# A change to a kernel

A Trainium2 kernel in Tile. Each change is traced through the code before it is run; then its result is given, and at the end why.

## The inputs

From the reference program:

~~~python
D_MODEL = 1024
BATCH = 1
SEQ = 1024
DEPTH = 2
DEC_BATCH = 8
DEC_SEQ = 8
PAST_LEN = 256
PAGE_SIZE = 128
N_A_LAYERS = DEPTH // 2
N_B_LAYERS = DEPTH - N_A_LAYERS
SSM_GROUP = 16
N_GROUPS = D_MODEL // SSM_GROUP
SSM_STATE = 64
SSM_CHUNK = 128
DT_MIN = 1e-3
DT_MAX = 1e-1
N_HEADS = 8
HEAD_DIM = 64
V_DIM = 2 * HEAD_DIM
QK_WIDTH = N_HEADS * 2 * HEAD_DIM
V_WIDTH = N_HEADS * V_DIM
D_FF = 2816
CONV_W = 3
Q_BLOCK = 128
NORM_EPS = 1e-6
kernel_name = 'yoco_s5_diffattn_convffn_step'
~~~

The reference program's inputs, by name, type and shape:

~~~text
x_prompt: float32 [1, 1024, 1024]
x_sample: float32 [8, 8, 1024]
state_ssm_re: float32 [1, 8, 64, 64]
state_ssm_im: float32 [1, 8, 64, 64]
state_conv: float32 [2, 8, 2, 5632]
cache_k: float32 [20, 128, 8, 128]
cache_v: float32 [20, 128, 8, 128]
page_table: int32 [8, 2]
a_pre_g: float32 [1, 1024]
a_post_g: float32 [1, 1024]
ssm_lam_re: float32 [1, 64, 64]
ssm_lam_im: float32 [1, 64, 64]
ssm_log_dt: float32 [1, 64]
ssm_b_re: float32 [1, 64, 64, 16]
ssm_b_im: float32 [1, 64, 64, 16]
ssm_c_re: float32 [1, 64, 16, 64]
ssm_c_im: float32 [1, 64, 16, 64]
ssm_d: float32 [1, 1024]
glu_w: float32 [1, 1024, 2048]
kv_norm_g: float32 [1024]
w_k: float32 [1024, 1024]
w_v: float32 [1024, 1024]
b_pre_g: float32 [1, 1024]
b_post_g: float32 [1, 1024]
w_q: float32 [1, 1024, 1024]
lam_q1: float32 [1, 64]
lam_k1: float32 [1, 64]
lam_q2: float32 [1, 64]
lam_k2: float32 [1, 64]
sub_g: float32 [1, 128]
w_o: float32 [1, 1024, 1024]
f_pre_g: float32 [2, 1024]
f_post_g: float32 [2, 1024]
w_up: float32 [2, 1024, 5632]
conv_w: float32 [2, 3, 5632]
conv_b: float32 [2, 5632]
w_down: float32 [2, 2816, 1024]
~~~

## The kernel

This version passes the check below. Parts that the changes do not touch are left out, as marked.

~~~python
import math
from contextlib import ExitStack
import concourse.bass as bass
import concourse.tile as tile
from concourse import mybir
from concourse.bass import ds, ts
from concourse.masks import make_identity
from concourse._compat import with_exitstack
F32 = mybir.dt.float32
BF16 = mybir.dt.bfloat16
F32R = mybir.dt.float32r
I32 = mybir.dt.int32
AF = mybir.ActivationFunctionType
ALU = mybir.AluOpType
AX = mybir.AxisListType
PSUM = bass.MemoryType.PSUM
DRAM = bass.MemoryType.DRAM
P = 128
D = 1024
KT = D // P
SEQ = 1024
NB = 8
NQ = 8
TS = NB * NQ
T = SEQ + TS
NTT = SEQ // P
G = 64
C = 16
S = 64
L = 8
NCH = SEQ // L
NU = NCH + NB
FF = 2816
F2 = 2 * FF
NF = FF // P
NH = 8
HD = 64
VD = 128
PAST = 256
EPS = 1e-6
LAM_INIT = 0.8 - 0.6 * math.exp(-0.3 * 1)
MAGIC = 12582912.0
RSQ_MAGIC = float(0x5F3759DF - (1 << 22) - (1 << 30))
TWO_PI = 6.283185
HALF_PI = 1.5707963
TG = SEQ + 10 * NB
def bc(ap, axis, n):
    a = ap.unsqueeze(axis)
    shp = list(a.shape)
    shp[axis] = n
    return a.broadcast_to(shp)
def consts():
    import numpy as np
    r = np.arange(P)
    h, j, q = r // 16, (r // 8) % 2, r % 8
    rows = np.stack([8.0 * 2.0 ** -(h + 1.0), q, j == 0, j == 1], axis=1).astype(np.float32)
    sel = ((h * NQ + q)[:, None] == np.arange(NH * NQ)[None, :]).astype(np.float32)
    return {"c_rows": rows, "c_sel": sel}
@with_exitstack
def trunk_kernel(ctx, tc, I, O):
    nc = tc.nc
    V = nc.vector
    A = nc.scalar
    PE = nc.tensor
    GP = nc.gpsimd
    uid = [0]
    def nm(s):
        uid[0] += 1
        return f"{s}_{uid[0]}"
    cpool = ctx.enter_context(tc.tile_pool(name="cpool", bufs=1))
    pspool = ctx.enter_context(tc.tile_pool(name="pspool", bufs=1, space=PSUM))
    dpool = ctx.enter_context(tc.tile_pool(name="dpool", bufs=1, space=DRAM))
    xpool = ctx.enter_context(tc.tile_pool(name="xpool", bufs=1, side="right"))
    def psum(tag="mm"):
        return pspool.tile([P, 512], F32, tag=tag, name=nm(tag), bufs=5 if tag == "mm" else 3)
    def psum_t():
        return psum("tr")
    def ctile(shape, tag, dtype=F32):
        return cpool.tile(shape, dtype, tag=tag, name=tag)
# ... lines 80 to 83 left out
    x1d = dpool.tile([T, D], F32, tag="x1d", name="x1d")
    zsd = dpool.tile([24, 96, P], F32, tag="zsd", name="zsd")
    def flat(t, n=512):
        return t[:, 0:n]
    def rstd_from(pool, ss, n, parts, tag, n_mean=D, bufs=None, pre=None):
        kw = {"bufs": bufs} if bufs else {}
        v = pool.tile([P, n], F32, tag=tag + "v", name=nm("rv"), **kw)
        s = pool.tile([P, n], F32, tag=tag + "s", name=nm("rs"), **kw)
        r = pool.tile([P, n], F32, tag=tag + "r", name=nm("rr"), **kw)
# ... lines 93 to 106 left out
    xh = xpool.tile([P, KT, T], F32R, tag="xT_hi", name="xT_hi")
    xl = xpool.tile([P, KT, T], F32R, tag="xT_lo", name="xT_lo")
    def split_evac(hi_ap, lo_ap, ps_ap, scale=None):
        if scale is None:
            A.copy(hi_ap, ps_ap)
            V.tensor_tensor(lo_ap, ps_ap, hi_ap.bitcast(F32), ALU.subtract)
        else:
            A.mul(hi_ap, ps_ap, scale)
            V.scalar_tensor_tensor(lo_ap, ps_ap, scale, hi_ap.bitcast(F32), op0=ALU.mult, op1=ALU.subtract)
    def pexp(pool, out, x, shape, tag):
        def pt(shp, t, dtype=F32):
            return pool.tile(shp, dtype, tag=t, name=nm(t))
# ... lines 119 to 124 left out
        V.tensor_scalar(n, xc, 1.4426950408889634, MAGIC, op0=ALU.mult, op1=ALU.add)
        V.tensor_scalar(n, n, MAGIC, None, op0=ALU.subtract)
# ... lines 127 to 131 left out
        V.tensor_scalar(p2, n, 127.0, 8388608.0, op0=ALU.add, op1=ALU.mult)
        V.scalar_tensor_tensor(out, q, 1.0, p2.bitcast(F32), op0=ALU.add, op1=ALU.mult)
    def s5(then):
        with ExitStack() as c5:
            c5l = ExitStack()
            small = c5.enter_context(tc.tile_pool(name="s5small", bufs=1, side="right"))
            keep = c5l.enter_context(tc.tile_pool(name="s5keep", bufs=1))
            def kt_(shape, tag):
                return (keep if tag in ("Dt", "Yt") else small).tile(shape, F32, tag=tag, name=tag)
            xp = I["x_prompt"][0].rearrange("(k j) d -> k j d", j=L)
            xq = I["x_sample"]
            xsd = dpool.tile([TS, D], F32, tag="xsd", name="xsd")
            def smp(w):
                gw = P // NB * C
                return xsd[:, w * gw : (w + 1) * gw].rearrange("(b j) (g c) -> g b j c", j=L, c=C)
# ... lines 147 to 153 left out
            PH = kt_([P, 4, 8], "PH")
# ... lines 155 to 161 left out
            with tc.tile_pool(name="s5prep", bufs=1, reuse_waits="tile") as pr:
                def pt(shape, tag, dtype=F32):
                    return pr.tile(shape, dtype, tag=tag, name=tag)
# ... lines 165 to 179 left out
                xj = [pr.tile([P, D], F32, tag="xj", name=nm("xj"), bufs=4) for _ in range(4)]
# ... lines 181 to 191 left out
                for j in range(L):
                    if j >= 4:
                        xj.append(pr.tile([P, D], F32, tag="xj", name=nm("xj"), bufs=4))
# ... lines 195 to 246 left out
                R = pt([G, 10, S], "R")
# ... lines 248 to 284 left out
                NT = pt([G, 4, L, 2, S], "NT")
# ... lines 286 to 304 left out
                EX = pt([G, 4, 2, S], "EX")
# ... lines 306 to 362 left out
            bp = c5l.enter_context(tc.tile_pool(name="s5blk", bufs=2, reuse_waits="tile"))
            up = c5l.enter_context(tc.tile_pool(name="s5unit", bufs=2, reuse_waits="tile"))
            BG = 8
            NBK = G // BG
            NE = NCH + 1
# ... lines 368 to 370 left out
            def bt_(tag, bufs=None):
                return bp.tile([P, BG, P], F32, tag=tag, name=nm(tag), **({"bufs": bufs} if bufs else {}))
            M1s = [bt_(f"M1{i}", 1) for i in range(2)]
            Rs = [up.tile([P, 3, NE], F32, tag=f"R{i}", name=f"R{i}", bufs=1) for i in range(3)]
# ... lines 375 to 406 left out
            def load(b):
                zk = bp.tile([P, L, P], F32, tag="zk", name=nm("zk"), bufs=3)
                nc.sync.dma_start(zk, xp[:, :, b * P : (b + 1) * P])
                blocks[b] = [zk]
            def scale(b):
                xg = bt_("xg")
                zk = blocks[b][0]
                blocks[b].append(xg)
                for j in range(L):
                    A.mul(v4(xg)[:, :, j], zk[:, j].rearrange("p (g c) -> p g c", c=C), rs[:, j : j + 1])
                    if j % 4 == 3:
                        yield
            def tables(b):
                gs = slice(b * BG, (b + 1) * BG)
                def tb(w):
                    return Dt[:, w, :, gs].rearrange("p j g -> p g j").unsqueeze(3).broadcast_to([P, BG, L, C])
                def yb(w):
                    return Yt[:, w, gs].unsqueeze(2).broadcast_to([P, BG, L, C])
# ... lines 425 to 440 left out
            def lags(b):
# ... lines 442 to 451 left out
                dd = bp.tile([C, BG, C], F32, tag="dd", name=nm("dd"), bufs=1)
# ... lines 453 to 457 left out
            def ut(tag, w=P, bufs=2):
                return up.tile([P, 3, w], F32, tag=tag, name=nm(tag), bufs=bufs)
# ... lines 460 to 479 left out
            def states(k):
                b, u0, nu = units[k]
                U, M2, za = live[k]
                ps, pw = psum(), psum()
                for i in range(nu):
                    PE.matmul(ps[:, i * NU : (i + 1) * NU], M2[:, i, 0:P], U[:, i], start=True, stop=True)
                for i in range(nu):
                    PE.matmul(pw[:, i * P : (i + 1) * P], M2[:, i, 64 : 64 + P], U[:, i, NB:NU], start=True, stop=True)
                live[k] = U, za, ps, pw
            def factors(k):
                g0, nu = units[k][0] * BG + units[k][1], units[k][2]
                A.copy(Rs[k % 3][:, 0:nu, 1:NCH], bc(r8[:, g0 : g0 + nu], 2, NCH - 1))
            def scan(k):
                b, u0, nu = units[k]
                U, za, ps, pw = live[k]
                R = Rs[k % 3]
# ... lines 496 to 506 left out
                E = ut("E", NE)
# ... lines 508 to 533 left out
            def gelu(k):
                b, u0, nu = units[k]
                zk, ps = blocks[b][0], live.pop(k)
                A.activation(zk[:, :, u0 * C : (u0 + nu) * C].rearrange("p t (u c) -> p u t c", c=C),
                             ps[:, 0 : nu * P].rearrange("p (u t c) -> p u t c", t=L, c=C),
                             AF.Gelu_apprx_tanh)
                zs = up.tile([P, P], F32, tag="zs", name=nm("zs"))
                A.activation(zs[0 : 32 * nu], ps[0 : 32 * nu, 3 * P : 4 * P], AF.Gelu_apprx_tanh)
                nc.sync.dma_start(zsd[k, 0 : 32 * nu], zs[0 : 32 * nu])
            def z_out(b):
                zk = blocks.pop(b)[0]
                pz = [psum_t(), psum()]
                for jh in range(2):
# ... lines 547 to 559 left out
            with tc.manual_schedule():
                def run(*gs):
                    for g in gs:
                        next(g, None)
# ... lines 564 to 575 left out
                for k in range(-1, nun):
                    b, i = k // 3, k % 3
                    if k + 2 < nun:
                        turn(k + 2)
                    zo = z_out(b - 1) if i == b % 2 and b > 0 else iter(())
                    run(zo)
                    if k >= 0:
                        out(k)
                    if i == 1 and b + 1 < NBK:
                        lag = lags(b + 1)
                        run(lag)
# ... lines 587 to 593 left out
                    if k + 2 < nun:
                        factors(k + 2)
                    if i == b % 2 and b > 0 and b + 2 < NBK:
                        load(b + 2)
                    if i == 1 and b + 1 < NBK:
                        run(lag)
                        if b + 2 < NBK:
                            tab = tables(b + 2)
                            run(tab)
                            if b % 2 == 0:
                                ang = angles(b // 2 + 1)
                                run(ang)
                    if i == 2 and b + 2 < NBK:
                        sca = scale(b + 2)
                        run(sca, tab)
                        if b % 2 == 0:
                            run(ang)
                    if i == 0 and b + 1 < NBK:
                        run(sca, tab)
                for _ in z_out(NBK - 1):
# ... lines 614 to 621 left out
            wim = ps[0:G, S:P]
            q = slice(0, G)
            V.tensor_tensor(fs[:, 0], wre, lf[q, 0], ALU.mult)
            V.tensor_tensor(ft[:, 0], wim, lf[q, 1], ALU.mult)
# ... lines 626 to 637 left out
            lre = bc(l4[:, 0], 1, 4)
            lim = bc(l4[:, 1], 1, 4)
            V.tensor_tensor(gs_[:, 0], pv[:, :, 0], lre, ALU.mult)
            V.tensor_tensor(gt_[:, 0], pv[:, :, 1], lim, ALU.mult)
            V.tensor_tensor(gs_[:, 1], pv[:, :, 0], lim, ALU.mult)
            V.tensor_tensor(gt_[:, 1], pv[:, :, 1], lre, ALU.mult)
            V.tensor_tensor(gs_[:, 0], gs_[:, 0], gt_[:, 0], ALU.subtract)
            V.tensor_tensor(gs_[:, 1], gs_[:, 1], gt_[:, 1], ALU.add)
            for s, o in enumerate(("ssm_re_sample", "ssm_im_sample")):
                nc.sync.dma_start(O[o][0].rearrange("(q b) g p -> (b g) q p", b=2), gs_[:, s])
    wstack = ExitStack()
    pools = {}
    ORDER = [NTT] + list(range(NTT))
    ORDER_U = [0, 3, 1, 4, 2, 5, 6, NTT, 7]
    ORDER_O = [NTT, 0, 3, 1, 4, 2, 5, 6, 7]
    def open_w():
        pools["w"] = wstack.enter_context(tc.tile_pool(name="wpool", bufs=1, reuse_waits="tile"))
    def open_dense():
        if "w" not in pools:
            open_w()
        pools["ph"] = wstack.enter_context(tc.tile_pool(name="phase", bufs=1, reuse_waits="tile"))
    def close_dense():
        wstack.close()
        pools.clear()
    NWX = 11
    def wslot(name, dtype=F32):
        c = pools["wc"] = (pools.get("wc", -1) + 1) % NWX
        return pools["w"].tile([P, 1024], dtype, tag=f"wx{c}", name=nm(name), bufs=1)
    def load_w(parts, gains=None):
        wp = pools["w"]
        raw = wp.tile([P, 1024], F32, tag="raw", name=nm("raw"), bufs=2)
        hi, lo = wslot("whi", F32R), wslot("wlo", F32R)
        for view, src in parts:
            nc.sync.dma_start(view(raw), src)
        if gains is not None:
            n = gains.shape[1]
            rv = raw.rearrange("p (n w) -> p n w", n=n)
# ... lines 675 to 678 left out
    NACC, NGR = 14, 5
    def slot(tag, shape=None, dtype=F32):
        al = {"gx": "acc", "post": "acc", "junk": "gr"}
        shp, bufs = {"acc": ([P, 2 + SEQ + NB * 10], NACC), "gx": ([P, 4, 2 * P], NACC), "gr": ([P, 512], NGR),
                     "xr": ([P, D], 2), "junk": ([P, D], NGR), "post": ([P, D], NACC),
                     "cvo": ([P, 4, 18], 2), "cpar": ([P, 2 * NF, 20], 1), "ss": ([P, 1], 4)}[tag]
        tag = al.get(tag, tag)
        return pools["ph"].tile(shape or shp, dtype, tag=tag, name=nm(tag), bufs=bufs)
    def mm3(out, lh, ll, rh, rl, start, stop, skip=False):
        kw = {"skip_group_check": True} if skip else {}
        PE.matmul(out, lh, rh, start=start, stop=False, **kw)
        PE.matmul(out, lh, rl, start=False, stop=False, **kw)
        PE.matmul(out, ll, rh, start=False, stop=stop, **kw)
    def tokens(tt):
        return (tt * P, P) if tt < NTT else (SEQ, TS)
    def row_bcast(src):
        t = slot("post")
        nc.sync.dma_start(t, src.partition_broadcast(P))
        return t
    def square_sum(y, n):
        junk = slot("junk", dtype=BF16)
        ss = slot("ss")
        A.activation(junk[0:n, 0 : y.shape[1]], y, AF.Square, accum_out=ss[0:n])
        return ss[0:n]
    def rms_rstd(t, n):
        return rstd_from(pools["ph"], square_sum(t, n), 1, n, "n1", bufs=4)
    sums = {}
    def part(y, tt, post, cs):
        n = tokens(tt)[1]
        ss = square_sum(y[:, cs], n)
        if tt in sums:
            p = sums[tt]
            V.scalar_tensor_tensor(p, ss, -0.5 / D, p, op0=ALU.mult, op1=ALU.add)
        else:
            p = sums[tt] = pools["ph"].tile([P, 1], F32, tag=f"pre{tt}", name=nm("pre"), bufs=1)[0:n]
            V.tensor_scalar(p, ss, -0.5 / D, -0.5 * EPS, op0=ALU.mult, op1=ALU.add)
        V.tensor_tensor(y[:, cs], y[:, cs], post[0:n, cs], ALU.mult)
    def tail_a(y, tt, post, xsrc, xdst, last=False, rest=slice(0, D)):
        t0, n = tokens(tt)
        xr = slot("xr")
        nc.sync.dma_start(xr[0:n], xsrc(tt))
        halves = (slice(512, D), slice(0, 512)) if last else (slice(0, D),)
        ss = square_sum(y[:, rest], n)
        for hs in halves if last else (rest,):
            V.tensor_tensor(y[:, hs], y[:, hs], post[0:n, hs], ALU.mult)
        r = rstd_from(pools["ph"], ss, 1, n, "n1", bufs=4, pre=sums.pop(tt, None))
        for hs in halves:
            V.scalar_tensor_tensor(y[:, hs], y[:, hs], r[0:n], xr[0:n, hs], op0=ALU.mult, op1=ALU.add)
            nc.sync.dma_start(xdst(tt)[:, hs], y[:, hs])
    def tail_n(y, tt, gain=None):
        n = tokens(tt)[1]
        r = rms_rstd(y, n)
        if gain is None:
            A.mul(y, y, r[0:n])
        else:
            V.scalar_tensor_tensor(y, y, r[0:n], gain[0:n], op0=ALU.mult, op1=ALU.mult)
    def transposed(y, n):
        ps = psum_t()
        m = y.shape[1] // P
        for c in range(m):
            PE.transpose(ps[:, c * n : (c + 1) * n], y[:, c * P : (c + 1) * P], ident[0:n, 0:n])
        return ps[:, 0 : m * n].rearrange("p (c t) -> p c t", c=m)
    def tail_b(y, tt, scale=None):
        t0, n = tokens(tt)
        for h in range(2):
            split_evac(xh[:, 4 * h : 4 * h + 4, t0 : t0 + n], xl[:, 4 * h : 4 * h + 4, t0 : t0 + n],
                       transposed(y[:, 512 * h : 512 * h + 512], n), scale)
    HT = 384
    class Combos:
        def __init__(self):
            self.tiles = [slot("acc", [P, 3, HT], F32R) for _ in range(8)]
        def view(self, s, part, kt, n=1):
            t, a = divmod(4 * s + kt, 3)
            return self.tiles[4 * part + t][:, a : a + n]
        def rhs(self, s, kt):
            return [self.view(s, part, kt)[:, 0] for part in range(2)]
        def store(self, s, t, c0):
            k = 0
            while k < 4:
                n = min(3 - (4 * s + k) % 3, 4 - k)
                hi, lo = [self.view(s, part, k, n)[:, :, c0 : c0 + P] for part in range(2)]
                split_evac(hi, lo, t[:, k : k + n])
                k += n
        def pair(self, ya, yb, tt):
            t0 = tt * P
            tr = lambda y: transposed(y, P)
            t1, t2, t3, t4 = [slot("gr") for _ in range(4)]
            a, b = slice(0, 512), slice(512, D)
            V.tensor_tensor(t1, yb[:, a], ya[:, a], ALU.subtract)
            V.tensor_tensor(t3, yb[:, b], yb[:, a], ALU.subtract)
            V.tensor_tensor(t2, yb[:, b], t1, ALU.subtract)
            V.tensor_tensor(t4, ya[:, b], t2, ALU.subtract)
            split_evac(xh[:, 0:4, t0 : t0 + P], xl[:, 0:4, t0 : t0 + P], tr(t1))
            split_evac(xh[:, 4:8, t0 : t0 + P], xl[:, 4:8, t0 : t0 + P], tr(yb[:, b]))
            for s, t in enumerate((t2, t3, t4)):
                self.store(s, tr(t), t0 - HT)
    class Tail:
        def __init__(self):
            self.n, self.q, self.combos, self.gain, self.lag = [], [], None, None, 2
        def add(self, y, tt, *a, **kw):
            tail_a(y, tt, *a, **kw)
            self.norm()
            self.n.append((y, tt))
            if len(self.q) > self.lag:
                self.pop()
        def norm(self):
            for a in self.n:
                tail_n(*a, self.gain)
            self.q += self.n
            self.n = []
        def pop(self):
            if self.q:
                y, tt = self.q.pop(0)
                if self.combos and HT <= tt * P < 2 * HT:
                    self.combos.pair(self.first, y, tt)
                else:
                    tail_b(y, tt)
                    self.first = y
    tail = Tail()
    def x_in(tt):
        t0, n = tokens(tt)
        return I["x_prompt"][0, t0 : t0 + n] if tt < NTT else I["x_sample"].rearrange("b q d -> (b q) d")
    def x_out(tt):
        t0, n = tokens(tt)
        return O["y_prompt"][0, t0 : t0 + n] if tt < NTT else O["y_sample"].rearrange("b q d -> (b q) d")
    def x_scr(buf):
        def f(tt):
            t0, n = tokens(tt)
            return buf[t0 : t0 + n]
        return f
    def sample_pair(t=None):
        t = slot("gx", [P, KT, 2 * TS], F32R) if t is None else t
        A.copy(t[:, :, 0:TS], xh[:, :, SEQ:T].bitcast(F32))
        V.tensor_copy(t[:, :, TS : 2 * TS], xl[:, :, SEQ:T].bitcast(F32))
        return t
    def tok_mm(tt, units, xsx):
        t0, n = tokens(tt)
        ps = psum()
        for kt in range(KT):
            wh, wl = (u[:, kt % 2] for u in units[kt // 2])
            if n == P:
                mm3(ps, xh[:, kt, t0 : t0 + n], xl[:, kt, t0 : t0 + n], wh, wl, kt == 0, kt == KT - 1)
            else:
                PE.matmul(ps, xsx[:, kt], wh, start=kt == 0, stop=False)
                PE.matmul(ps, xsx[:, kt], wl, start=False, stop=kt == KT - 1)
        return ps
    def half_units(wsrc, half, gains=lambda k2: None):
        wv = wsrc.rearrange("(kt p) f -> p kt f", p=P)
        u3 = lambda t: t.rearrange("p (k f) -> p k f", f=512)
        hs = slice(half * 512, half * 512 + 512)
        units = []
        for k2 in range(KT // 2):
            hi, lo = load_w([(u3, wv[:, 2 * k2 : 2 * k2 + 2, hs])], gains(k2))
            units.append((u3(hi), u3(lo)))
        return units
    def fold_sample(dst, ps, t=None):
        t = slot("gr") if t is None else t
        A.copy(t[0:TS], ps[TS : 2 * TS])
        V.tensor_tensor(dst, ps[0:TS], t[0:TS], ALU.add)
    def glu_units(q):
        wv = I["glu_w"][0].rearrange("(kt p) f -> p kt f", p=P)
        u4 = lambda t: t.rearrange("p (k s f) -> p k s f", k=2, s=2)
        u3 = lambda t: t.rearrange("p (k f) -> p k f", k=2)
        us = []
        for k2 in range(KT // 2):
            hi, lo = load_w([(lambda r, s=s: u4(r)[:, :, s],
                              wv[:, 2 * k2 : 2 * k2 + 2, s * D + q * 256 : s * D + (q + 1) * 256])
                             for s in range(2)])
            us.append((u3(hi), u3(lo)))
        return us
    def glu(ws):
        zt = slot("acc")[0:TS, 0:D]
        zv = zt.rearrange("r (b g c) -> r b g c", g=8, c=16)
        for u in range(3):
            for j in range(min(3, 8 - 3 * u)):
                zs = zsd.rearrange("(b u) r w -> u r b w", u=3)[u, 32 * j : 32 * j + NB]
                nc.sync.dma_start(zv[:, :, 3 * u + j], zs.rearrange("s b (t c) -> (s t) b c", c=16))
        post = row_bcast(I["a_post_g"][0])
        tail.gain = row_bcast(I["f_pre_g"][0])
        ao = {}
        early, late = ORDER_U[:5], ORDER_U[5:]
        for q, tts, end in ((0, ORDER_U, ()), (1, ORDER_U, ()), (2, early, ()), (3, ORDER_U, early), (2, late, late)):
            if q or end:
                ws = glu_units(q)
            qs_ = slice(q * 256, (q + 1) * 256)
            for tt in tts:
                n = tokens(tt)[1]
                if q == 0:
                    ao[tt] = slot("acc")
                    if tt == ORDER_U[4]:
                        tail_b(zt, NTT)
                        xsx = sample_pair()
                ps = tok_mm(tt, ws, None if n == P else xsx)
                if n < P:
                    g = slot("gr")[0:n]
                    fold_sample(g, ps)
                else:
                    g = ps
                sg = slot("gr")
                A.activation(sg[0:n, 0:256], g[:, 256:512], AF.Sigmoid)
                V.tensor_tensor(ao[tt][0:n, qs_], g[:, 0:256], sg[0:n, 0:256], ALU.mult)
                y = ao[tt][0:n, 0:D]
                if tt in end:
                    if tt == 0:
                        tail.combos = Combos()
                    tail.add(y, tt, post, x_in, x_scr(x1d), rest=qs_)
                else:
                    part(y, tt, post, qs_)
            if q == 0:
                conv_params(0)
                lam_column(cpool)
        tail.norm()
    NPAR = 20
    NCV = 18
    LORD = (NTT, 0, 2, 4, 6)
    def conv_params(i):
        cpar = slot("cpar")
        pools["cpar"] = cpar
        for q in range(6):
            fq = min(8, 2 * NF - 8 * q)
            fs = slice(q * 8 * P, (q * 8 + fq) * P)
            rows = slot("xr")
            nc.sync.dma_start(rows[0:3, 0 : fq * P], I["conv_w"][i, :, fs])
            nc.sync.dma_start(rows[3:4, 0 : fq * P], I["conv_b"][i : i + 1, fs])
            nc.sync.dma_start(rows[4:NPAR, 0 : fq * P],
                                I["state_conv"][i].rearrange("b r f -> (b r) f")[:, fs])
            ps = psum_t()
            for f in range(fq):
                PE.transpose(ps[:, f * NPAR : (f + 1) * NPAR], rows[0:NPAR, f * P : (f + 1) * P],
                             ident[0:NPAR, 0:NPAR])
            V.tensor_copy(cpar[:, q * 8 : q * 8 + fq], ps[:, 0 : fq * NPAR].rearrange("p (f r) -> p f r", r=NPAR))
    def ffn_up(i, down):
        cp = pools["cpar"]
        tail.gain = None
        wv = I["w_up"][i].rearrange("(kt p) f -> p kt f", p=P)
        u3 = lambda t: t.rearrange("p (k f) -> p k f", f=P)
        st, cvos = {}, {}
        cb = tail.combos
        def inputs(f):
            raws, hbs = [], []
            for s in range(2):
                raw = pools["w"].tile([P, 1024], F32, tag="raw", name=nm("raw"), bufs=2)
# ... lines 921 to 929 left out
            V.tensor_tensor(s4, a12, s2, ALU.subtract)
            ws = []
            for r in (raws[0], s12, s34, raws[1]):
                hi, lo = u3(wslot("whi", F32R)), u3(wslot("wlo", F32R))
                split_evac(hi, lo, r)
                ws.append((hi, lo))
            for s in range(2):
                hb = slot("acc")
                hs = hb[:, 2 + SEQ :].rearrange("p (b r) -> p b r", r=10)
                GP.memset(hb[:, 0:2], 0.0)
                GP.tensor_copy(hs[:, :, 0:2], cp[:, s * NF + f, 4:NPAR].rearrange("p (b r) -> p b r", r=2))
                hbs.append(hb)
            st[f] = ws, hbs, []
        def prod(ps, w, k0, rhs, start):
            for k in range(4):
                rh, rl = rhs(k)
                mm3(ps[:, 0:HT], w[0][:, k0 + k], w[1][:, k0 + k], rh, rl, start and k == 0, k == 3, True)
        def x(k0, t0):
            return lambda k: (xh[:, k0 + k, t0 : t0 + HT], xl[:, k0 + k, t0 : t0 + HT])
        NAHEAD = 1
        def first(f):
            (wg, w12, w34, wv_), (hg, hv), _ = st[f]
            lo, hi = slice(2, 2 + HT), slice(2 + HT, 2 + 2 * HT)
            p1, p2, p3 = psum(), psum(), psum()
            v1, v2, v3 = [t[:, 0:HT] for t in (p1, p2, p3)]
# ... lines 955 to 975 left out
            yield
        def rest(f, s):
            ws, hbs, _ = st[f]
            hi, lo = ws[3 * s]
            hb = hbs[s]
            n0, wd = 2 * HT, T - 2 * HT
            hs = hb[:, 2 + SEQ :].rearrange("p (b r) -> p b r", r=10)
            ps = psum()
            for kt in range(KT):
                mm3(ps[:, 0:wd], hi[:, kt], lo[:, kt], xh[:, kt, n0:T], xl[:, kt, n0:T], kt == 0, kt == KT - 1)
            wp = SEQ - n0
            A.copy(hb[:, 2 + n0 : 2 + SEQ], ps[:, 0:wp])
            A.copy(hs[:, :, 2:10], ps[:, wp:wd].rearrange("p (b q) -> p b q", q=NQ))
        def conv(f, s):
            _, hbs, hcs = st[f]
            if s == 0 and f % 2 == 0:
                cvos[f] = slot("cvo")
            cvo = cvos[f - f % 2]
            ft = s * NF + f
            hb = hbs[s]
            hs = hb[:, 2 + SEQ :].rearrange("p (b r) -> p b r", r=10)
            hc = slot("acc")[:, 0:TG]
            A.activation(hc, hb[:, 2 : 2 + TG], AF.Identity, bias=cp[:, ft, 3:4], scale=cp[:, ft, 2:3])
# ... lines 999 to 1042 left out
        tail.combos = None
    class Down:
        WOP = ("b11", "t1", "t2", "b21", "b22", "t3", "t4")
        AOP = {"b11": 0, "b21": 1, "t4": 2, "t1": 3, "t2": 4, "t3": 5, "b22": 6}
# ... lines 1047 to 1061 left out
        def weights(self, c):
# ... lines 1063 to 1070 left out
            for e in range(2):
                raw = [pools["w"].tile([P, 1024], F32, tag="raw", name=nm("raw"), bufs=2) for _ in range(2)]
# ... lines 1073 to 1092 left out
        def load(self, c, n=99):
            if c < len(self.plan):
                if c not in self.loads:
                    self.loads[c] = self.weights(c)
                for _ in range(n):
                    if next(self.loads[c], 0) == 0:
                        break
        def piece(self):
            self.np = (self.np + 1) % 10
            return self.pc[self.np] if self.np < 7 else slot("acc", dtype=F32R)[:, 0:896]
        def upto(self, k):
            while self.staged <= min(k, len(self.steps) - 1):
                self.stage(self.staged)
                self.staged += 1
# ... lines 1107 to 1150 left out
        def begin(self):
            self.load(0)
            self.upto(1)
    def ffn_down(dn, i, xsrc, xdst, norm):
        acc = {}
        post = [None]
        nch = len(dn.plan)
        def done(tt):
            n = tokens(tt)[1]
            y = acc[tt][0:n, 0:D]
            if n < P:
                u = slot("xr")
                A.copy(u[0:n], acc[tt][n : 2 * n, 0:D])
                V.tensor_tensor(y, y, u[0:n], ALU.add)
            if norm:
                tail.add(y, tt, post[0], xsrc, xdst)
            else:
                tail_a(y, tt, post[0], xsrc, xdst, tt == NTT - 1)
# ... lines 1169 to 1192 left out
        def add(tt, h, ps):
            a = acc[tt][:, h * 512 : (h + 1) * 512]
            V.tensor_tensor(a, ps, a, ALU.add)
        def sample(k, c):
            gx, ws = dn.gx.pop(k), dn.ws[c]
            def prod(ps, o, w, start):
                for e in range(2):
                    for j in range(2):
                        PE.matmul(ps, gx[:, 2 * e + o, 0 : 2 * TS], ws[e, w][j], start=start and e + j == 0,
                                  stop=e + j == 2, skip_group_check=True)
# ... lines 1203 to 1212 left out
            def prod(ps, w, start):
                for e in range(2):
                    (ah, al), (wh, wl) = gx[e], ws[e, w]
                    o = dn.AOP[w]
                    mm3(ps, ah[:, o], al[:, o], wh, wl, start and e == 0, e == 1, True)
# ... lines 1218 to 1241 left out
        rest, ends = [], []
        def flush():
            while rest:
                g, cn = rest.pop()
                next(g)
                dn.load(cn, 1)
        def finish():
            while ends:
                done(ends.pop(0))
        for k, (c, tt) in enumerate(dn.steps):
# ... lines 1252 to 1287 left out
    def lam_column(lp):
        for t, src in ((kvgc, I["kv_norm_g"]), (bpgc, I["b_pre_g"][0])):
            g = slot("gr")
            nc.sync.dma_start(g[:, 0:KT], src.rearrange("(kt p) -> p kt", p=P))
            A.copy(t, g[:, 0:KT])
        pr_ = lp.tile([P, 2], F32, tag="lpr", name="lpr")
        for k in range(2):
            t = slot("gr")
            a, b = t[:, 0:HD], t[:, HD : 2 * HD]
            nc.sync.dma_start(a, I[f"lam_q{k + 1}"][0].partition_broadcast(P))
            nc.sync.dma_start(b, I[f"lam_k{k + 1}"][0].partition_broadcast(P))
            V.tensor_tensor(a, a, b, ALU.mult)
            V.tensor_reduce(pr_[:, k : k + 1], a, AX.X, ALU.add)
        e = lp.tile([P, 2], F32, tag="le", name="le")
        pexp(lp, e, pr_, [P, 2], "lx")
        V.tensor_tensor(nlam, e[:, 1:2], e[:, 0:1], ALU.subtract)
        V.tensor_scalar(nlam, nlam, -LAM_INIT, None, op0=ALU.add)
        g = slot("gr")
        nc.sync.dma_start(g[:, 0:1], I["sub_g"][0].rearrange("(e o) -> e o", o=1))
        V.tensor_scalar(sgc, g[:, 0:1], 1.0 - LAM_INIT, None, op0=ALU.mult)
    NK = PAST + NQ
    class Samples:
        def __init__(self, pool):
            self.pool = pool
            t = self.t = lambda shape, tag, bufs=1: pool.tile(shape, F32, tag=tag, name=nm(tag), bufs=bufs)
# ... lines 1313 to 1328 left out
            self.pgt = pool.tile([1, NB * 2], I32, tag="pgt", name="pgt", bufs=1)
# ... lines 1330 to 1346 left out
        def new_keys(self):
            ks = slot("acc")[0:TS, 0:D]
            nc.sync.dma_start(ks, kd[SEQ:T])
            self.ksT = slot("cpar", [P, NH, TS])
            ps = psum_t()
            for h in range(NH):
                PE.transpose(ps[:, h * TS : (h + 1) * TS], ks[:, h * P : (h + 1) * P], ident[0:TS, 0:TS])
            V.tensor_copy(self.ksT, ps.rearrange("p (h t) -> p h t", t=TS))
        def page(self, cache, b, n):
            t = slot("acc")
            pg = nc.sync.value_load(self.pgt[0:1, 2 * b + n : 2 * b + n + 1], min_val=0,
                                    max_val=I["cache_k"].shape[0] - 1)
            nc.sync.dma_start(t[:, 0:D], I[cache][ds(pg, 1)].rearrange("o p h e -> (o p) (h e)"))
            return t
# ... lines 1361 to 1391 left out
        def weights(self, b):
            st, cb = self.st.pop(b)
            ps = psum_t()
            for n in range(3):
                w = min(P, NK - n * P)
                PE.matmul(ps[0:w, n * TS : (n + 1) * TS], st[:, n * P : n * P + w], cb, start=True, stop=True)
            if b % 4 == 0:
                self.wt = slot("xr", [P, 4, 3, TS])
            wt = self.wt[:, b % 4]
            A.copy(wt[:, 0:2], ps[:, 0 : 2 * TS].rearrange("p (n t) -> p n t", t=TS))
            A.copy(wt[0:NQ, 2], ps[0:NQ, 2 * TS : 3 * TS])
            self.w[b] = wt
# ... lines 1404 to 1427 left out
    def kv_proj(sa):
        kvg = lambda k2: kvgc[:, 2 * k2 : 2 * k2 + 2]
        xsx = sample_pair()
# ... lines 1431 to 1438 left out
        def q_steps():
            for half in range(2):
                ps = psum()
                for k2 in range(KT // 2):
                    raw = pools["w"].tile([P, 1024], F32, tag="raw", name=nm("raw"), bufs=2)
# ... lines 1444 to 1491 left out
    def attention():
        with ExitStack() as ca:
            ap1 = ca.enter_context(tc.tile_pool(name="att1", bufs=1, reuse_waits="tile"))
            ap = ca.enter_context(tc.tile_pool(name="att", bufs=1, reuse_waits="tile"))
            def at(shape, tag, bufs=1, dtype=F32, pool=None):
                return (pool or ap).tile(shape, dtype, tag=tag, name=nm(tag), bufs=bufs)
            wq = I["w_q"][0].rearrange("(kt p) f -> p kt f", p=P)
            heads = {}
            QY = (1, 3, 5)
            def bias(h):
                tb = at([P, SEQ], "tb", 2, pool=ap1)
                if h == 0:
                    GP.iota(tb, pattern=[[4, SEQ]], base=-4 * (SEQ - P), channel_multiplier=-4,
                            allow_small_or_imprecise_dtypes=True)
                    GP.affine_select(tb[:, SEQ - P :], tb[:, SEQ - P :], pattern=[[-1, P]], compare_op=ALU.is_ge,
                                     fill=-1e32, base=0, channel_multiplier=1)
                else:
                    GP.tensor_scalar(tb, heads[h - 1]["tb"], 0.5, None, op0=ALU.mult)
                return tb
            def values_in(h):
                v = heads[h]["v"] = at([P, NTT, VD], f"v{h % 2}")
                (nc.sync if h else GP).dma_start(v, vd[0:SEQ, h * P : (h + 1) * P].rearrange("(n p) e -> p n e", p=P))
            def prep(h):
                hc = slice(h * P, (h + 1) * P)
                H = heads[h] = {}
# ... lines 1517 to 1560 left out
            def row_in(tt):
                t0, n = tokens(tt)
                e = D if tt == NTT else D - 2 * P
                rows[tt] = at([P, D], ("kr", "row")[tt % 2])
                nc.sync.dma_start(rows[tt][0:n, 0:e], od[t0 : t0 + n, 0:e])
            def row_T(tt):
                t = rows.pop(tt)
                if tt < NTT:
                    for h in (NH - 2, NH - 1):
                        A.copy(t[:, h * P : (h + 1) * P], heads[h]["oh"][:, tt])
                tail_b(t[0 : tokens(tt)[1]], tt, sgc)
            us = []
            def o_weights(k2):
                wv = I["w_o"][0].rearrange("(kt p) f -> p kt f", p=P)
                tags = (("qwh", "qwl"), ("kh00", "kh10"), ("kl00", "kl10"), ("qx00", "qx10"))[k2]
                raw = at([P, 2, 512], "qraw")
                hi, lo = [at([P, 2, 512], t, 1, F32R) for t in tags]
                nc.sync.dma_start(raw, wv[:, 2 * k2 : 2 * k2 + 2, 0:512])
                A.copy(hi, raw)
                (GP if k2 < OWG else V).tensor_tensor(lo, raw, hi.bitcast(F32), ALU.subtract)
                us.append((hi, lo))
            def o_half(tt, us, xsx):
                t0, n = tokens(tt)
                ps = tok_mm(tt, us, xsx)
                o = at([P, 512], "oo", 2)
                if n == P:
                    A.copy(o, ps)
                else:
                    fold_sample(o[0:n], ps, at([P, 512], "oo", 2))
                (GP if tt in OL else nc.scalar).dma_start(yod[t0 : t0 + n], o[0:n])
            def stage_a(h, i):
                H = heads[h]
# ... lines 1593 to 1595 left out
                S_ = [at([P, SEQ], f"S{j}", 4) for j in range(2)]
# ... lines 1597 to 1612 left out
            def stage_b(h, i, S_, sl, mid=None):
                H = heads[h]
                nk = (i + 1) * P
                rl, cc = at([P, 2], "rl", 3), at([P, 1], "cc", 3)
                V.reciprocal(rl, sl)
                V.scalar_tensor_tensor(cc, sl[:, 0:1], rl[:, 1:2], nlam, op0=ALU.mult, op1=ALU.mult)
                V.scalar_tensor_tensor(S_[0][:, 0:nk], S_[1][:, 0:nk], cc, S_[0][:, 0:nk],
                                       op0=ALU.mult, op1=ALU.add)
                po = psum()
                for kb0 in range(0, i + 1, 4):
                    nb = min(4, i + 1 - kb0)
                    wt = at([P, 4, P], "wt", 3)
                    ps = psum_t()
                    for b in range(nb):
                        PE.transpose(ps[:, b * P : (b + 1) * P], S_[0][:, (kb0 + b) * P : (kb0 + b + 1) * P], ident)
                    A.copy(wt[:, 0:nb], ps[:, 0 : nb * P].rearrange("p (b q) -> p b q", q=P))
                    if mid is not None and kb0 == 0:
                        mid()
                    for b in range(nb):
                        kb = kb0 + b
                        PE.matmul(po[:, 0:VD], wt[:, b], H["v"][:, kb], start=kb == 0, stop=kb == i)
                oh = H["oh"][:, i]
                A.mul(oh, po[:, 0:VD], rl[:, 0:1])
                oj = at([P, VD], "oj", 2, BF16)
                A.activation(oj, oh, AF.Square, accum_out=H["ss"][:, i : i + 1])
                if h == NH - 1:
                    r = rstd_from(ap, H["ss"][:, i : i + 1], 1, P, "n1", n_mean=VD, bufs=2)
                    V.tensor_scalar(oh, oh, r, None, op0=ALU.mult)
                elif i == QORD[-1]:
                    r = rstd_from(ap, H["ss"], NTT, P, "no", n_mean=VD)
                    V.tensor_tensor(H["oh"], H["oh"], bc(r, 2, VD), ALU.mult)
                    if h < NH - 2:
                        nc.sync.dma_start(od[0:SEQ, h * P : (h + 1) * P].rearrange("(n p) e -> p n e", p=P),
                                          H["oh"])
            for _ in prep(0):
                pass
            LA = 3
            OL = (0,)
            OWG = 4
            OWN = (-3, -2, -1, 0)
            STEPS = [0, 1, 1, 2, 2, 3, 3, 4, 4, 4]
            steps = {}
            QORD = [0, 1, 2, 3, 4, 5, 6, 7]
            items = [(h, QORD[i] if h < NH - 1 else NTT - 1 - i) for h in range(NH) for i in range(NTT)]
            live = {}
            for n in range(-LA, len(items)):
                if n + LA < len(items):
                    live[n + LA] = stage_a(*items[n + LA])
                for hn in range(1, NH):
                    for _ in range(STEPS.count(n - NTT * (hn - 1)) if n > -LA else sum(x <= n - NTT * (hn - 1) for x in STEPS)):
                        if hn not in steps:
                            steps[hn] = prep(hn)
                        next(steps[hn], None)
# ... lines 1666 to 1673 left out
                if n % NTT == 0:
                    heads[h]["ss"] = at([P, NTT], "sso", 2)
                    heads[h]["oh"] = at([P, NTT, VD], "oh", 2)
                if n == (NH - 1) * NTT:
                    row_in(NTT)
                    row_in(NTT - 1)
                if h < NH - 1:
                    stage_b(h, i, *live.pop(n))
                elif i == NTT - 1:
                    row_T(NTT)
                    row_in(i - 1)
                    stage_b(h, i, *live.pop(n))
                else:
                    def mid():
                        if i == NTT - 2:
                            o_half(NTT, us, sample_pair(at([P, KT, 2 * TS], "v0", 1, F32R)))
                        else:
                            o_half(i + 2, us, None)
                    stage_b(h, i, *live.pop(n), mid)
                    row_T(i + 1)
                    if i:
                        row_in(i - 1)
            o_half(1, us, None)
            row_T(0)
            o_half(0, us, None)
    def o_proj():
        ws = half_units(I["w_o"][0], 1)
        post = row_bcast(I["b_post_g"][0])
        tail.gain, tail.lag = row_bcast(I["f_pre_g"][1]), 1
        conv_params(1)
        xsx = sample_pair()
        for tt in ORDER_O:
            if tt == 0:
                tail.combos = Combos()
            t0, n = tokens(tt)
            y = slot("acc")
            nc.sync.dma_start(y[0:n, 0:512], yod[t0 : t0 + n])
            ps = tok_mm(tt, ws, xsx)
            if n == P:
                A.copy(y[:, 512:D], ps)
            else:
                fold_sample(y[0:n, 512:D], ps)
            tail.add(y[0:n, 0:D], tt, post, x_scr(x2d), x_scr(x3d))
        tail.norm()
    dtile = lambda name, shape: dpool.tile(shape, F32, tag=name, name=name)
    x2d = dtile("x2d", [T, D])
    gd = dtile("gd", [NF, P, TG])
    x3d = dtile("x3d", [T, D])
    kd = dtile("kd", [T, D])
    vd = dtile("vd", [T, D])
    od = dtile("od", [T, D])
    yod = dtile("yod", [T, 512])
    kvgc = ctile([P, KT], "kvg")
    bpgc = ctile([P, KT], "bpg")
    nlam = ctile([P, 1], "nlam")
    sgc = ctile([P, 1], "sgc")
    first = {}
    def glu_first():
        open_w()
        first["ws"] = glu_units(0)
    s5(glu_first)
    open_dense()
    glu(first["ws"])
    down = Down(0)
    ffn_up(0, down)
    ffn_down(down, 0, x_scr(x1d), x_scr(x2d), True)
    with tc.tile_pool(name="satt", bufs=1, reuse_waits="tile") as sp:
        kv_proj(Samples(sp))
# ... lines 1742 to 1746 left out
    ffn_up(1, down)
    ffn_down(down, 1, x_scr(x3d), x_out, False)
    close_dense()
_INS = ["x_prompt", "x_sample", "state_ssm_re", "state_ssm_im", "state_conv", "cache_k", "cache_v", "page_table",
        "a_pre_g", "a_post_g", "ssm_lam_re", "ssm_lam_im", "ssm_log_dt", "ssm_b_re", "ssm_b_im", "ssm_c_re",
        "ssm_c_im", "ssm_d", "glu_w", "kv_norm_g", "w_k", "w_v", "b_pre_g", "b_post_g", "w_q", "lam_q1", "lam_k1",
        "lam_q2", "lam_k2", "sub_g", "w_o", "f_pre_g", "f_post_g", "w_up", "conv_w", "conv_b", "w_down"]
_OUTS = [("y_prompt", (1, SEQ, D)), ("y_sample", (NB, NQ, D)), ("ssm_re_prompt", (1, 1, G, S)),
         ("ssm_im_prompt", (1, 1, G, S)), ("conv_prompt", (2, 1, 2, F2)), ("k_prompt", (1, SEQ, NH, VD)),
         ("v_prompt", (1, SEQ, NH, VD)), ("ssm_re_sample", (1, NB, G, S)), ("ssm_im_sample", (1, NB, G, S)),
         ("conv_sample", (2, NB, 2, F2)), ("k_sample", (NB, NQ, NH, VD)), ("v_sample", (NB, NQ, NH, VD))]
def kernel(**inputs):
# ... lines 1759 to 1762 left out
    arrays, I, O = {}, {}, {}
    for name, a in [(n, inputs[n]) for n in _INS] + list(consts().items()):
        a = np.ascontiguousarray(a)
        arrays[f"in_{name}_dram"] = a
        I[name] = nc.dram_tensor(f"in_{name}_dram", a.shape, mybir.dt.from_np(a.dtype), kind="ExternalInput").ap()
    for name, shape in _OUTS:
        O[name] = nc.dram_tensor(f"out_{name}_dram", shape, F32, kind="ExternalOutput").ap()
# ... lines 1770 to 1774 left out
~~~

## The check

Each version is built for the chip and then run in the instruction-level simulator with its race detector on. The run must end, and the outputs must be finite and agree with the reference within bounds. A version can fail by a data race, a semaphore race, a deadlock, NaN or inf, wrong values, a read of memory that it has not written, or a refusal by the build. The simulator fills memory that was never written with NaN and refuses most reads of bytes that still belong to an earlier tile. Tile gives a tile its slot at its first write; tiles of one tag take their slots in the order in which the code first writes them, while other ready work may be reordered; a deadlock over slots is found when the kernel is built. The race detector takes semaphore waits and drains, with what follows from them, as order. Queue order serves between TensorE's matmuls and transposes, except in the row-tile case below; on another engine it does not order a compute instruction's write after an earlier compute instruction's read, whatever the distance. It also counts as data races, when nothing orders them, two engines on one PSUM bank and 32-partition quadrant, reads included; two matmuls from different row tiles of one tiling mode into one bank and quadrant; and two Pool instructions in which different Q7 cores both read or both write the same 16 partitions, the cores being counted from each operand's start partition. A wait on an engine's compute instruction covers its earlier compute instructions. Most reads of SBUF or PSUM bytes last written under another tensor's name are refused, padding included.

## Change 1, to the kernel above

~~~diff
--- before.py
+++ after.py
@@ -650,6 +650,7 @@
     ORDER = [NTT] + list(range(NTT))
     ORDER_U = [0, 3, 1, 4, 2, 5, 6, NTT, 7]
     ORDER_O = [NTT, 0, 3, 1, 4, 2, 5, 6, 7]
+    EARLY, LATE = ORDER_O[:5], ORDER_O[5:]
     def open_w():
         pools["w"] = wstack.enter_context(tc.tile_pool(name="wpool", bufs=1, reuse_waits="tile"))
     def open_dense():
@@ -705,14 +706,14 @@
     sums = {}
     def part(y, tt, post, cs):
         n = tokens(tt)[1]
-        ss = square_sum(y[:, cs], n)
+        ss = square_sum(y, n)
         if tt in sums:
             p = sums[tt]
             V.scalar_tensor_tensor(p, ss, -0.5 / D, p, op0=ALU.mult, op1=ALU.add)
         else:
             p = sums[tt] = pools["ph"].tile([P, 1], F32, tag=f"pre{tt}", name=nm("pre"), bufs=1)[0:n]
             V.tensor_scalar(p, ss, -0.5 / D, -0.5 * EPS, op0=ALU.mult, op1=ALU.add)
-        V.tensor_tensor(y[:, cs], y[:, cs], post[0:n, cs], ALU.mult)
+        V.tensor_tensor(y, y, post[0:n, cs], ALU.mult)
     def tail_a(y, tt, post, xsrc, xdst, last=False, rest=slice(0, D)):
         t0, n = tokens(tt)
         xr = slot("xr")
@@ -856,12 +857,11 @@
         post = row_bcast(I["a_post_g"][0])
         tail.gain = row_bcast(I["f_pre_g"][0])
         ao = {}
-        early, late = ORDER_U[:5], ORDER_U[5:]
-        for q, tts, end in ((0, ORDER_U, ()), (1, ORDER_U, ()), (2, early, ()), (3, ORDER_U, early), (2, late, late)):
-            if q or end:
+        for q in range(4):
+            if q:
                 ws = glu_units(q)
             qs_ = slice(q * 256, (q + 1) * 256)
-            for tt in tts:
+            for tt in ORDER_U:
                 n = tokens(tt)[1]
                 if q == 0:
                     ao[tt] = slot("acc")
@@ -877,13 +877,11 @@
                 sg = slot("gr")
                 A.activation(sg[0:n, 0:256], g[:, 256:512], AF.Sigmoid)
                 V.tensor_tensor(ao[tt][0:n, qs_], g[:, 0:256], sg[0:n, 0:256], ALU.mult)
-                y = ao[tt][0:n, 0:D]
-                if tt in end:
+                if q == 3:
                     if tt == 0:
                         tail.combos = Combos()
-                    tail.add(y, tt, post, x_in, x_scr(x1d), rest=qs_)
-                else:
-                    part(y, tt, post, qs_)
+                    y = ao[tt][0:n, 0:D]
+                    tail.add(y, tt, post, x_in, x_scr(x1d))
             if q == 0:
                 conv_params(0)
                 lam_column(cpool)
@@ -1687,7 +1685,7 @@
                     def mid():
                         if i == NTT - 2:
                             o_half(NTT, us, sample_pair(at([P, KT, 2 * TS], "v0", 1, F32R)))
-                        else:
+                        elif i + 2 in EARLY:
                             o_half(i + 2, us, None)
                     stage_b(h, i, *live.pop(n), mid)
                     row_T(i + 1)
@@ -1702,18 +1700,36 @@
         tail.gain, tail.lag = row_bcast(I["f_pre_g"][1]), 1
         conv_params(1)
         xsx = sample_pair()
-        for tt in ORDER_O:
-            if tt == 0:
-                tail.combos = Combos()
-            t0, n = tokens(tt)
-            y = slot("acc")
-            nc.sync.dma_start(y[0:n, 0:512], yod[t0 : t0 + n])
-            ps = tok_mm(tt, ws, xsx)
-            if n == P:
-                A.copy(y[:, 512:D], ps)
-            else:
-                fold_sample(y[0:n, 512:D], ps)
-            tail.add(y[0:n, 0:D], tt, post, x_scr(x2d), x_scr(x3d))
+        for half, tts in ((1, ORDER_O), (0, LATE)):
+            if half == 0:
+                ws = half_units(I["w_o"][0], 0)
+            hs = slice(512 * half, 512 * half + 512)
+            os_ = slice(512 - 512 * half, D - 512 * half)
+            for tt in tts:
+                if tt == 0 and half:
+                    tail.combos = Combos()
+                t0, n = tokens(tt)
+                end = half == 0 or tt in EARLY
+                if end:
+                    y = slot("acc")[0:n, 0:D]
+                    nc.sync.dma_start(y[:, os_], yod[t0 : t0 + n])
+                    if half:
+                        part(y[:, os_], tt, post, os_)
+                    yh = y[:, hs]
+                else:
+                    yh = slot("gr")[0:n]
+                ps = tok_mm(tt, ws, xsx)
+                if n == P:
+                    A.copy(yh, ps)
+                else:
+                    fold_sample(yh, ps)
+                if end:
+                    tail.add(y, tt, post, x_scr(x2d), x_scr(x3d), rest=hs)
+                else:
+                    part(yh, tt, post, hs)
+                    nc.sync.dma_start(yod[t0 : t0 + n], yh)
+                    tail.norm()
+                    tail.pop()
         tail.norm()
     dtile = lambda name, shape: dpool.tile(shape, F32, tag=name, name=name)
     x2d = dtile("x2d", [T, D])
~~~

### Trace

1. The hunks, in order.
- H1: adds `EARLY, LATE = ORDER_O[:5], ORDER_O[5:]`, so EARLY = [8, 0, 3, 1, 4] and LATE = [2, 5, 6, 7].
- H2: `part` takes an already sliced `y`; touches tags "gr" (junk), "ss", "pre{tt}", and `sums`.
- H3 and H4: `glu` runs four quarters over all of ORDER_U, calls no `part`, and ends every tile at q = 3 with `rest` = all of D. Touches "acc", "gr", "xr", "wx{c}".
- H5: `o_half(i + 2, ...)` runs only for tiles in EARLY; touches `yod`, "oo", PSUM "mm".
- H6: `o_proj` gets two passes, half 1 over ORDER_O and half 0 over LATE; touches `yod`, "acc", "gr", "wx{c}", "raw", `xh`, `xl`, the `tail` queues.

2. `part` operands. `y[:, os_]` is [n, 512]; `post[0:n, cs]` has the same width. `junk[0:n, 0:512]` is BF16 in a 2048-byte "gr" slot. Both VectorE inputs start at partition 0. `sums` is empty on entering `o_proj`, because `glu` no longer fills it. `tail_a` pops each entry. The body of `rstd_from` that uses `pre` is left out.

3. `glu` values. With `rest=slice(0, D)` and `pre=None`, `tail_a` squares all 1024 columns and multiplies all by `post`. All four quarters of `ao[tt]` are written by then. Tail order [0, 3, 1, 4, 2, 5, 6, 8, 7], lag 2: the first pop comes in add 4 (tile 0, `self.first`), add 5 pops 3 as `pair(0, 3)`. By then tile 3's q = 3 matmuls are traced. Each pop rewrites only the `xh` columns of a finished tile.

4. `glu` "acc" slots, NACC = 14. At q = 3: post, gain and nine `ao` hold 11; `zt` was released after `tail_b(zt, NTT)`. Combos needs 8 more, at first write. Slot t holds indices 3t to 3t+2 of `4*s+kt`, so one `pair` writes all four hi and four lo tiles.

5. Releases at the first pair, in the add for tile 2. Live: post, gain, nine `ao` = 11, since `ao[0]` is still read as `ya` in this pair. After t1 to t4 on VectorE and `tr(yb[:, b])`, `ao[0]` and `ao[3]` free: 9 live, 5 free. Three more slots are needed for 8 combo tiles.

6. Who frees them? `ao[1]` is freed by `tail_b` and `pair(1, 4)`. That pair's reads of `ya`, `yb` are t1 to t4 (four "gr" slots) and `tr(yb[:, b])` (PSUM "tr", 3 slots). Freeing `ao[1]`, `ao[4]` gives 7 free; one more needs `pair(2, 5)`, or `ao[6]`, `ao[8]`, `ao[7]` through `tail_b`.

7. Was the passing code in the same count? In it the first pair came at the fifth early add (tile 2, q = 3), with all nine `ao` also live. The pass `(3, ORDER_U, early)` continued, then `(2, late, late)`. So there too only 5 slots were free after pair(0, 3), on step 5's count. This disagrees with a kernel that passes, so the count is rerun.

8. Recount of the pops. add k: `norm()` moves earlier tiles to q, then `len(self.q) > 2` pops. Add 0: q = []. Add 3: q = [0]. Add 1: q = [0, 3]. Add 4: q = [0, 3, 1], pop 0. Add 2: q = [3, 1, 4], pop 3, the pair. The timing stands. In the old code the stores at that point waited for slots until later tiles were freed.

9. How the old code was freed. store s = 0 writes t0, t1 (hi, lo): 4 slots. s = 1 (indices 4 to 7) needs t2 hi and lo: slots 5 and 6, so the lo write blocks, holding one "tr" tile; s = 2 holds "tr" or t4 in "gr". Later work is reorderable: `tail_b(ao[1])` needs "tr" tiles in tag order. Tags are first written in code order, so tr(t4) takes the second "tr" slot and blocks on t3 hi, leaving one slot. `pair(1, 4)` t1 to t4 need four "gr" slots; t3 and t4 of pair(0, 3) are freed after their transposes, so all are free. Its VectorE reads free `ao[1]`; tr(t1) and `tr(yb[:, b])` run in turn through the one slot and free `ao[4]`. Free count rises by 2: t2 lo and t3 hi get slots. "tr" of s = 1 frees.

10. The last slot, t3 lo. `pair(1, 4)` stores only s = 2's lo part for t3 block; each blocked store holds a "tr" tile: two are held. `tail_b(ao[2])` and `pair(2, 5)`'s VectorE reads run with the third, freeing `ao[2]`. All 8 are then placed. This chain rests on the same tail order [0, 3, 1, 4, 2, 5] in both versions, and the new code needs fewer matmuls before tile 5 ends. The suspicion closes on `V.tensor_tensor(t4, ya[:, b], t2, ...)` freeing `ao[2]`.

11. `yod` writers. `mid` runs i + 2 = 7 down to 2; EARLY keeps 4 and 3. Tiles 8, 1, 0 have their own `o_half` calls. Half 1 reads `yod` only for EARLY: all written. For LATE, half 1 writes `yod` with columns 512:1024 already scaled by `post`; half 0 loads them into `os_` = 512:1024 without a second `part`. `rest=hs` squares the unscaled half only. Each half is scaled and summed once. Tile tracks the DRAM write before the read.

12. `xh` for LATE tiles. `row_T` still fills tiles 2, 5, 6, 7. `pair` rewrites `xh` only at its own `tt`. Pops, lag 1: add 3 pops 8; add 1 pops 0; add 4 pops pair(0, 3); tile 2 (not end): norm, pop 1; tile 5: pair(1, 4); tiles 6, 7: queue empty. No LATE column is overwritten before half 0. Half 0: add 2, 5; add 6 pops 2; add 7 pops pair(2, 5), after tile 5's matmuls. Final q = [6, 7], n empty. The old code also ended on [6, 7]: add 7 popped 5.

13. `o_proj` "acc": post, gain, `xsx` = 3, combos 8, leaving 3. At pair(0, 3): y0, y3, y1, y4 live, then y0 and y3 free: 5 + 8 = 13. Half 0: `xsx` is passed but unread, so it is free; post, gain, 8 combos leave 4, and y2, y5, y6, y7 are exactly 4.

14. "wx" slots: 11 tags, half 1 holds 8, half 0 takes 3 others, then waits for half 1's release, which needs tile 7's matmuls. Those need "mm" slots, freed by `A.copy(yh, ps)` and `fold_sample(yh, ps)`, all earlier in code than the loads. The end of `load_w` is left out; "raw" waits touch nothing upstream.

15. Weighing. No fault was followed to a failure. The riskiest points are the "acc" count in step 13, closed at exactly 14, and the `yod` round trip, closed by the half 1 `dma_start(yod[t0 : t0 + n], yh)`. The version is expected to pass; a slot deadlock is the remaining risk.

Verdict before the run: it passes the check (chance of passing: 77 in 100).

### Result

The version passed the check. It also gave the right result on a Trainium2 chip.

## Why change 1 passed

A near version deadlocked:

~~~text
DeadlockException: Deadlock detected!
Tile xr_3339_18445 (needed by I-18446, InstDMACopy from kernel.py::720) is waiting for a slot of tag 'xr' of pool 'phase' (bufs=2); all of that tag's slots are held by xr_3304_18262, xr_3318_18336.
Tile acc_3281_18146 (needed by I-18172, InstTensorCopy from kernel.py::1720) is waiting for a slot of tag 'acc' of pool 'phase' (bufs=14); all of that tag's slots are held by acc_3158_17588, acc_3159_17590, acc_3186_17723, acc_3187_17724, acc_3188_17725, acc_3189_17726, acc_3190_17727, acc_3191_17728, acc_3192_17729, acc_3193_17730, acc_3228_17881, acc_3246_17963, acc_3271_18080, acc_3276_18113.
[cut]
~~~

From that version to this one (the hunks that bear on the fault; 4 others are left out):

~~~diff
--- before.py
+++ after.py
@@ -1701,28 +1701,34 @@
         conv_params(1)
         xsx = sample_pair()
-        ys = {}
-        for half, tts in ((1, ORDER_O), (0, ORDER_O[5:])):
+        for half, tts in ((1, ORDER_O), (0, LATE)):
             if half == 0:
                 ws = half_units(I["w_o"][0], 0)
             hs = slice(512 * half, 512 * half + 512)
+            os_ = slice(512 - 512 * half, D - 512 * half)
             for tt in tts:
-                if tt == 0:
+                if tt == 0 and half:
                     tail.combos = Combos()
                 t0, n = tokens(tt)
-                if half:
-                    ys[tt] = slot("acc")
-                y = ys[tt][0:n, 0:D]
-                if tt in EARLY_O:
-                    nc.sync.dma_start(y[:, 0:512], yod[t0 : t0 + n])
-                    part(y, tt, post, slice(0, 512))
+                end = half == 0 or tt in EARLY
+                if end:
+                    y = slot("acc")[0:n, 0:D]
+                    nc.sync.dma_start(y[:, os_], yod[t0 : t0 + n])
+                    if half:
+                        part(y[:, os_], tt, post, os_)
+                    yh = y[:, hs]
+                else:
+                    yh = slot("gr")[0:n]
                 ps = tok_mm(tt, ws, xsx)
                 if n == P:
-                    A.copy(y[:, hs], ps)
+                    A.copy(yh, ps)
                 else:
-                    fold_sample(y[:, hs], ps)
-                if half and tt not in EARLY_O:
-                    part(y, tt, post, hs)
+                    fold_sample(yh, ps)
+                if end:
+                    tail.add(y, tt, post, x_scr(x2d), x_scr(x3d), rest=hs)
                 else:
-                    tail.add(y, tt, post, x_scr(x2d), x_scr(x3d), rest=hs)
+                    part(yh, tt, post, hs)
+                    nc.sync.dma_start(yod[t0 : t0 + n], yh)
+                    tail.norm()
+                    tail.pop()
         tail.norm()
     dtile = lambda name, shape: dpool.tile(shape, F32, tag=name, name=name)
~~~

A tight place is tag "acc" in `o_proj`, `NACC` = 14. The first two rules come from the code, the third from the check's text: a `y` stays live until its tail pop, a tile popped as `self.first` stays until its `pair` if one reads it, and tiles of one tag are first written in code order.

The near version gave every tile `ys[tt] = slot("acc")` in half 1 and popped nothing for tiles 2, 5, 6, 7. After pair(0, 3), post, gain, 8 combo tiles, y1 and y4 hold 12. y2 and y5 make 14, and y6 waits. The message fits: likely acc_3158 and acc_3159 are post and gain, acc_3186 to acc_3193 the combos, the four others y1, y4, y2, y5, and acc_3281 is y6. Only pair(1, 4) frees y1 and y4. It was traced in half 0, so its "gr" tiles likely stood behind the `junk` of tile 6, which needs y6. The 'xr' wait is likely downstream.

This version puts a late half in `yh = slot("gr")[0:n]`, parks it with `nc.sync.dma_start(yod[t0 : t0 + n], yh)`, and calls `tail.norm()` and `tail.pop()`, so pair(1, 4) is traced at tile 5. Half 0 then needs 2 + 8 + 4 = 14 slots. The original kernel was safe because `tail.add` ended every tile in one pass.

The trace in hindsight. Steps 12 and 13 decided it: half 0 needs exactly 14 slots. False steps:
- Step 4, "hold 11": `xsx` is also "acc", read by tile 8 at q = 3; 12.
- Steps 5 and 7, "5 free": 4. Step 6, "7 free": 6.
- Step 9, "the lo write blocks": t2 hi already blocks; `ao[1]`, `ao[4]` place t2, `xsx` and `post` place t3. Also "blocks on t3 hi": store s = 2 first writes index 8, which lies in t2.
- Step 10, "fewer matmuls": 33 `tok_mm` calls in both versions.
- Step 13, "5 + 8 = 13": `xsx` is free after tile 8; 12.

The pass settles the slot doubt and the `yod` order. Steps 2 and 14 rested on left-out `rstd_from` and `load_w` lines; step 12 assumed an empty queue on entry.

To carry over. When a change splits a tile's work into two passes, count the live tiles of its tag at each first write, including aliased tags ("gx", "post") and tiles held in a deferred queue. Check that the instruction freeing a slot does not need a tile of another tag that comes later in code order than one the blocked work writes.
